# A change to a kernel

A Trainium2 kernel in raw Bass. Each change is traced through the code before it is run; then its result is given, and at the end why.

## The inputs

From the reference program:

~~~python
D_MODEL = 1024
BATCH = 1
SEQ = 256
DEPTH = 1
EPS = 1e-6
A_GROUPS = 8
A_GROUP_DIM = D_MODEL // A_GROUPS
A_WIDTH = A_GROUPS * A_GROUP_DIM
CHUNK = 128
B_HEADS = 8
B_HEAD_DIM = D_MODEL // 16
B_V_DIM = 2 * B_HEAD_DIM
QK_WIDTH = B_HEADS * 2 * B_HEAD_DIM
B_WIDTH = B_HEADS * B_V_DIM
Q_BLOCK = 128
IN_COLS = 2 * A_WIDTH + 2 * QK_WIDTH + B_WIDTH
N_GROUPS = 4
EXPERTS_PER_GROUP = 8
N_EXPERTS = N_GROUPS * EXPERTS_PER_GROUP
TOP_K = 2
D_EXPERT = D_MODEL // 4
MOE_BLOCK = 128
DEPTH_2 = 2
GRID_W = 64
CTX_LEN = 256
HEAD_DIM = 64
ATTN_W = D_MODEL // 2
N_Q_HEADS = ATTN_W // HEAD_DIM
N_KV_HEADS = N_Q_HEADS // 4
Q_PER_KV = N_Q_HEADS // N_KV_HEADS
KV_W = N_KV_HEADS * HEAD_DIM
POOL_W = D_MODEL // 4
POOL_WINDOWS = (2, 4, 8, 16)
N_POOL_GROUPS = len(POOL_WINDOWS)
POOL_GROUP_W = POOL_W // N_POOL_GROUPS
FFT_W = D_MODEL // 4
N_FFT_GROUPS = 4
FFT_GROUP_W = FFT_W // N_FFT_GROUPS
MIX_W = ATTN_W + POOL_W + FFT_W
IN_W = ATTN_W + 2 * KV_W + POOL_W + FFT_W
def setup_inputs(seed=0):
    out = dict(first_inputs(seed))
    for name, value in second_inputs(seed + 1).items():
        if name != "x":
            out[name + "_2"] = value
    return out
def setup_inputs(seed=0):
    import zlib
    import numpy as np
    out = dict(_drawn_inputs(seed))
    spreads = {}
    factors = {'v_norm_g': 14.325,
     'b_s': 8.96,
     'q_norm_g': 4.628,
     'k_norm_g': 3.259,
     'lambda_k1': 8.0,
     'lambda_q2': 8.0,
     'sub_norm_g': 12.29,
     'b_gate': 3.435,
     'b_rg': 31.397,
     'b_re': 17.588,
     'ctx_2': 4.879,
     'ada_b_2': 18.107,
     'q_gain_2': 40.918,
     'k_gain_2': 37.606,
     'pool_scale_2': 28.456,
     'norm2_g': 3.868,
     'c_ctx_2': 3.094,
     'ffn1_w_gu_2': 3.885,
     'ffn1_w_down_2': 3.96,
     'fft_w_2': 3.798,
     'ffn2_w_gu_2': 3.929,
     'ffn2_w_down_2': 3.912}
    for name, (base, spread) in spreads.items():
        noise = np.random.default_rng([zlib.crc32(name.encode()), seed]).standard_normal(out[name].shape)
        drawn = base * np.exp(spread * noise) if base else spread * noise
        out[name] = __import__('jax').numpy.asarray(drawn.astype(out[name].dtype))
    for name, factor in factors.items():
        out[name] = (out[name] * factor).astype(out[name].dtype)
    return out
~~~

## The kernel

This version passes the check below. Parts that the changes do not touch are left out, as marked.

~~~python
import math
from collections import Counter
from contextlib import ExitStack
from concourse import mybir
F32 = mybir.dt.float32
F32R = mybir.dt.float32r
ACT = mybir.ActivationFunctionType
ALU = mybir.AluOpType
AX = mybir.AxisListType.X
P = 128
D = 1024
KT = D // P
S = 256
TB = S // P
# ... lines 15 to 17 left out
N_GROUPS, PER_GROUP = 4, 8
N_EXPERTS = N_GROUPS * PER_GROUP
# ... lines 20 to 24 left out
ADA_W = 512
ADA_GROUPS = [ADA_W] * 4 + [ADA_W // 2]
ADA_UNITS = len(ADA_GROUPS) * KT
CT_W = 32
COL_TILES = P // CT_W
HD = 64
# ... lines 31 to 36 left out
N1, N2, BG, VG, CV, PS, FG, SN, QN, KN, QG2, KG2, N_COLS = 0, 8, 16, 32, 40, 56, 60, 68, 69, 70, 71, 73, 75
IDENT, MEAN_D, MEAN_P, MEAN_HD, ROT, DUP0, DUP1, DFT_C, DFT_S, N_MATS = range(10)
# ... lines 39 to 56 left out
class Tally:
# ... lines 58 to 63 left out
    def next(self, key, by=1):
        self.n[key] += by
        return self.at(key)
# ... lines 67 to 79 left out
    return next((p for p in range(pos - 1, -1, -1) if copy_slot(p) == copy_slot(pos)), None)
def build(nc, a, out):
    ctx = ExitStack()
    with ctx:
# ... lines 84 to 94 left out
        XC = sb("XC", [P, KT, 2 * S])
# ... lines 96 to 101 left out
        T = [sb(f"T{i}", [P, 512]) for i in range(6)]
        SQ = T[4:6]
        ACC = T[4]
        union_of = {"R0": cursor[0]}
        R = [sb(f"R{i}", [P, 512]) for i in range(2)]
        MATS = sb("MATS", [P, N_MATS, P])
        WR = sb("WR", [P, KT, N_GROUPS + N_EXPERTS])
        BR = sb("BR", [P, N_GROUPS + N_EXPERTS])
        PT = sb("PT", [P, N_COLS])
# ... lines 111 to 117 left out
        EPSC = sb("EPSC", [P, 1])
        SM, SM2 = sb("SM", [P, 32]), sb("SM2", [P, 32])
        SM3 = sb("SM3", [P, 16])
# ... lines 121 to 124 left out
        MH, ML = at(0, "MH", [P, KT, S], F32R), at(8, "ML", [P, KT, S], F32R)
# ... lines 126 to 141 left out
        def in_raw(name, slot, offset, shape, dt=F32):
            n = 4
            for d in shape[1:]:
                n *= d
            assert offset + n <= 4 * CHUNK
# ... lines 147 to 153 stand in the diff
        A12 = in_raw("A12", 3, 3584, [P, 2, TB, N_EXPERTS])
        ASUM = in_raw("ASUM", 3, 4096, [P, TB, N_EXPERTS])
        GM = in_raw("GM", 3, 4352, [P, TB, N_EXPERTS])
        GP = in_raw("GP", 3, 4608, [P, 2 * TB, N_EXPERTS])
        V4 = in_raw("V4", 3, 5120, [P, 4, TB])
# ... lines 159 to 169 left out
        JUNK = R[1][:, 0:S]
        YH, YL = HI[1][:, 0:D], HI[1][:, D:2 * D]
        HFC = at(0, "HFC", [P, KT, S])
# ... lines 173 to 178 stand in the diff
        HI.append(at(75, "HI2", [P, CHUNK], F32R))
# ... lines 180 to 196 left out
        ADW[0] += [at(64 + 8 * i, f"ADW{i}", [P, KT, S])[:] for i in range(2)]
# ... lines 198 to 204 stand in the diff
        raw_loaded = [sem(f"raw_loaded{i}") for i in range(RAW_SLOTS)]
# ... lines 206 to 212 left out
        names = (
            "xa_loaded xb_loaded gain_loaded ident_loaded ctx_loaded rows_loaded ws_loaded mats_loaded misc_loaded mix_consts_loaded "
            "tables_loaded out_stored "
            "gain_done params_done xn_done x_done ws_done stats_done z_done scores_done probT_done pv_done "
            "logits_done tok_done rank_done base_done rows_done first_done second_done main_done turn_done y_done "
            "gate_done acc_done part_done rot_done dup_done pool_done "
# ... lines 219 to 225 stand in the diff
            "o_ready gate_ready exp4_ready exp2_ready tok_ready rows_ready first_ready sil_ready yhigh_ready silu_ready hf_ready q_copied kd_ready v_ready pf_ready pm_ready "
            "ab_ready ft_ready mix_hi outb_ready "
            "pool_step ws_masked pwb_zero acc_ready").split()
        E = {n: sem(n) for n in names}
        dma_total = Counter()
        def mat(i):
            return MATS[:, i, :]
        def bank2(b):
            return B[b][:].rearrange("p (a n) -> p a n", a=2)
        def pair(x, j):
            return x[:, 2 * j:2 * j + 2, :].rearrange("p a n -> p (a n)")
        def attention_pairs(l):
            pairs = [(h, P * i, 0, 2 * S) for h in range(0, 8, 2) for i in range(TB)]
            if l + 1 < LAYERS:
                pairs += [(h, S + P * i, S, S) for h in range(0, 8, 2) for i in range(TB)]
# ... lines 241 to 247 stand in the diff
        MIX_GROUPS = ((0, 1, 2), (3, 4))
        def group(unit):
            return unit // ADA_UNITS, unit % ADA_UNITS // KT, unit % KT
# ... lines 251 to 272 left out
        def bc(x, dim, shape):
            return x.unsqueeze(dim).to_broadcast(shape)
        block = ctx.enter_context(nc.Block())
        @block.sync
        def _(sp):
# ... lines 278 to 324 left out
            def into(block, e):
                s = block % 4
                sp.dma_start(W13[s][:, 0], w1[:, e, :, :]).then_inc(w13_loaded[s], 16)
                sp.dma_start(W13[s][:, 1], w3[:, e, :, :]).then_inc(w13_loaded[s], 16)
            def out_of(block, e):
                s = block % 4
                sp.dma_start(W2T[s][:], w2[:, e, :, :]).then_inc(w2_loaded[s], 16)
            for c in range(4):
# ... lines 333 to 336 left out
                if c == 0:
                    sp.wait_ge(E["sc_read"], 2 * TB * HEADS)
                    sp.dma_start(MT[:], a["moe_tables"]).then_inc(E["tables_loaded"], 16)
                elif c == 1:
                    sp.wait_ge(E["pv_done"], HEADS)
                    sp.wait_ge(E["ya_ready"], 8)
                    into(0, 0)
                elif c == 2:
                    sp.wait_ge(E["zb_ready"], KT // 2)
                    into(1, 1)
            for c in range(4):
# ... lines 348 to 356 stand in the diff
            out_of(2, 2)
            out_of(3, 3)
            expert = list(range(N_EXPERTS))
            for i in range(2, PAIRS):
                blocks = [b for b in (2 * i, 2 * i + 1) if b < BLOCKS]
                if blocks[-1] >= N_EXPERTS and len(expert) == N_EXPERTS:
                    sp.wait_ge(E["eid_ready"], 1)
                    expert += [sp.value_load(EIDI[0:1, j:j + 1], min_val=0, max_val=N_EXPERTS - 1) for j in range(EXTRA)]
                sp.wait_ge(E["main_done"], i - 1)
                for b in blocks:
                    into(b, expert[b])
                sp.wait_ge(E["y_done"], 2 * (i - 1))
                for b in blocks:
                    out_of(b, expert[b])
            sp.wait_ge(E["y_done"], 2 * (PAIRS - 1))
# ... lines 372 to 378 left out
            for j in range(4):
                half, blk = j // 2, j % 2
                cols = slice(half * D // 2, (half + 1) * D // 2)
                sp.wait_ge(E["outb_ready"], j + 1)
                sp.dma_start(out[0, blk * P:(blk + 1) * P, cols], OUTB[:, blk, cols]).then_inc(E["out_stored"], 16)
            sp.wait_ge(E["out_stored"], 64)
        @block.gpsimd
        def _(pool):
            t = Tally(pool)
# ... lines 388 to 408 stand in the diff
                ins = nc.gpsimd.tensor_tensor(acc if first else sq, x, x, ALU.mult)
                if not first:
# ... lines 411 to 421 stand in the diff
                for k in range(EVEN):
                    pool.wait_ge(E["x_ready"], t.next("x_ready"))
                    ins = square_into(k, 0, sets * S, k == 0)
                    if k < EVEN - 1:
                        link(ins)
                ins.then_inc(E["acc_ready"], 1)
                t.n["x_ready"] += sets * (KT - EVEN)
            def even_squares_in_turn():
                for k in range(4):
                    pool.wait_ge(E["x_ready"], t.next("x_ready"))
                    link(square_into(k, 0, 2 * S, k == 0))
                for v in range(2):
                    for k in range(4, EVEN):
                        pool.wait_ge(E["x_ready"], t.next("x_ready"))
# ... lines 436 to 438 left out
                    ins.then_inc(E["acc_ready"], 1)
# ... lines 440 to 443 left out
            def ada_weights(n0, n1, fresh=None):
                for n in range(n0, n1):
                    l, g, k = group(n)
                    place, c0, w = n % 4, COL_TILES * sum(ADA_GROUPS[:g]), ADA_GROUPS[g] * COL_TILES
                    if fresh and n - n0 == 2:
                        fresh()
                    if n >= 4:
                        pool.wait_ge(ada_used[place], n // 4)
                    rows = a["ada_w_2"][l][k * P:(k + 1) * P, c0:c0 + w]
                    pool.dma_start(ADW[l][place][:, 0:w // S, :], rows.rearrange("p (b n) -> p b n", n=S))\
                        .then_inc(ada_loaded[place], 16)
# ... lines 455 to 457 left out
            def yb_used():
# ... lines 459 to 465 left out
            pool.dma_start(BR[:, 0:N_GROUPS], a["b_rg"][0].partition_broadcast(P)).then_inc(E["misc_loaded"], 16)
            pool.dma_start(BR[:, N_GROUPS:], a["b_re"][0].partition_broadcast(P)).then_inc(E["misc_loaded"], 16)
# ... lines 468 to 474 left out
            pool.wait_ge(E["ws_loaded"], 16)
# ... lines 476 to 485 stand in the diff
            pool.dma_start(TRIG[:], a["trig"]).then_inc(E["mix_consts_loaded"], 16)
# ... lines 487 to 490 left out
            for l in range(LAYERS):
                for g in range(4):
                    p0 = HD * (g % 2)
                    pool.dma_start(PWB[p0:p0 + HD, l, g // 2, p0:p0 + HD], a["pool_w_2"][l, g])\
                        .then_inc(E["mix_consts_loaded"], 16)
            dma_total["mix"] = 16 * (4 + 4 * LAYERS)
            t.n["x_ready"] += KT // 2
            after_ffn(2)
            pool.wait_ge(E["pf_ready"], 4)
            ada_weights(ADA_UNITS, ADA_UNITS + 3 * KT)
            even_squares_in_turn()
# ... lines 502 to 504 left out
            ada_weights(ADA_UNITS + 3 * KT, 2 * ADA_UNITS)
# ... lines 506 to 508 left out
        def _(ve):
            t = Tally(ve)
            V = nc.vector
            def link(ins):
                ins.then_inc(E["vec_step"], 1)
                ve.wait_ge(E["vec_step"], t.next("vec_step"))
            def got(name):
                ve.wait_ge(E[name], t.next(name))
            def products():
                s, n = t.use()
                ve.wait_ge(slot_used[s], n)
            def prep(words=CHUNK):
                s = t.take()
                ve.wait_ge(hi_done[s], t.next(f"split{s}"))
# ... lines 523 to 527 left out
            def rstd(r):
                got("std_ready")
                link(V.reciprocal(r, r))
# ... lines 531 to 563 left out
            V.tensor_scalar(GQ[:, 1:2], PT[:, SN:SN + 1], 1.0 - LAM_INIT, None, ALU.mult).then_inc(E["params_ready"], 1)
            def ada_read(l, g):
                w = ADA_GROUPS[g] // P
                m0 = COL_TILES * sum(ADA_GROUPS[:g]) // P
                got("ada_done")
                for j0, j1, factor in ((0, 2, 0.5), (2, 4, 1.0)) if g == 1 else ((0, 4, 0.5 if g == 4 else 1.0),):
                    tiles = slice(m0 + w * j0, m0 + w * j1)
                    o = B[7][:, 2 * w * j0:2 * w * j1].rearrange("p (m v) -> p m v", v=2)
                    ins = V.scalar_tensor_tensor(MOD[:, l, tiles, :], o, factor,
                                                 bc(ADB[:, l, tiles], 2, [P, w * (j1 - j0), 2]), ALU.mult, ALU.add)
                ins.then_inc(E["mod_read"], 1)
            for c in range(12):
                prep()
                t.use()
                if 1 <= c <= 8:
                    r = R[(c - 1) % 2][:]
                    rstd(r)
                    gain = GQ[:, 0:1] if c - 1 < 4 else PT[:, KN:KN + 1]
                    V.scalar_tensor_tensor(pair(QK, c - 1), pair(QK, c - 1), gain, r, ALU.mult, ALU.mult)\
# ... lines 583 to 588 stand in the diff
            got("lam_exps")
            link(V.tensor_tensor(SM[:, 4:5], SM[:, 3:4], SM[:, 2:3], ALU.subtract))
            link(V.tensor_scalar(SM[:, 5:6], SM[:, 4:5], -LAM_INIT, None, ALU.add))
            neg_lam = SM[:, 5:6]
            ss = SM[:, 8:24].rearrange("p (b g) -> p b g", b=TB)
            for h in range(HEADS):
                sc = SC[h % 2]
                got("scores_done")
                for i in range(TB):
# ... lines 598 to 600 left out
                    for c in range(2):
                        V.scalar_tensor_tensor(sc[i][:, c, :], ND[:, i, 0:nk], 2.0 ** -(h + 1), B[c][:, P * i:P * i + nk],
                                               ALU.mult, ALU.add).then_inc(E["sc_read"], 1)
                        t.next("sc_read")
                    ve.wait_ge(E["sc_read"], t.at("sc_read"))
# ... lines 606 to 609 left out
                ve.wait_ge(E["exp_ready"], t.next("exp_ready", TB))
# ... lines 611 to 623 left out
                if h < 4:
# ... lines 625 to 627 left out
                    sq = T[2][:].rearrange("p (b n) -> p b n", b=TB)
# ... lines 629 to 654 left out
                else:
# ... lines 656 to 658 left out
                    ve.wait_ge(E["ya_ready"], 2 * j + 1)
# ... lines 660 to 667 left out
            for j in range(4):
# ... lines 669 to 678 left out
                    V.tensor_tensor(T[4 + n][:], B[b + 2 + n][:], gates[n][:], ALU.mult).then_inc(E["up_read"], 1)
# ... lines 680 to 696 stand in the diff
                n = 1
                for d in dims:
                    n *= d
                x = RT[:, i, 0:TB * n].rearrange("p (b n) -> p b n", b=TB)
                return x.rearrange("p b (g j) -> p b g j", g=dims[0]) if len(dims) == 2 else x
            def last(x, n):
# ... lines 703 to 709 stand in the diff
            el = logits[:, :, N_GROUPS:].rearrange("p b (g j) -> p b g j", g=N_GROUPS)
            m, s4, gate, kmax = (SM2[:, 8 + 2 * i:10 + 2 * i].unsqueeze(2) for i in range(4))
            def first_max(x, is_max, n, desc, key):
                link(V.tensor_tensor(key, is_max, bc(desc, 1, [P, TB, n]), ALU.mult))
# ... lines 714 to 717 left out
            V.tensor_tensor(d4, gl, last(m, 4), ALU.subtract).then_inc(E["top_ready"], 1)
            ve.wait_ge(E["top_ready"], 1)
# ... lines 720 to 731 left out
            ve.wait_ge(E["m2_ready"], 1)
            link(V.tensor_tensor(key8, rest, last(m, 8), ALU.is_equal))
            first_max(oh2, key8, 8, DESC[:, N_GROUPS:], key8)
            for c, oh in enumerate((oh1, oh2)):
                for b in range(TB):
                    ins = V.tensor_tensor(A12[:, c, b, :].rearrange("p (g j) -> p g j", g=N_GROUPS),
                                          bc(oh[:, b, :], 1, [P, 4, 8]), bc(oh4[:, b, :], 2, [P, 4, 8]), ALU.mult)
            link(ins)
            V.tensor_tensor(ASUM[:], A12[:, 0], A12[:, 1], ALU.add).then_inc(E["assign_ready"], 1)
            def low(i):
                blk, half = i // 2, i % 2
# ... lines 743 to 750 stand in the diff
            ve.wait_ge(E["tables_loaded"], 16)
            count = B[2][0:N_EXPERTS, 0:2]
# ... lines 753 to 756 left out
            V.tensor_copy(NBB[:], NB[:, 0:1].to_broadcast([N_EXPERTS, P])).then_inc(E["extra_ready"], 1)
# ... lines 758 to 779 left out
            V.tensor_reduce(V4[:, 0:2, :].rearrange("p q b -> p (q b)"), GP[:], AX, ALU.add).then_inc(E["slot_ready"], 1)
# ... lines 781 to 799 left out
            def unselect(i):
                slot = MT[:, MT_SLOT + i:MT_SLOT + i + 1]
                link(V.tensor_scalar(EQT, GBC[:, 0, :], slot, None, ALU.is_equal))
                V.scalar_tensor_tensor(SELT[i % 2][:], GBC[:, 1, :], slot, EQT, ALU.is_equal, ALU.add)\
                    .then_inc(E["selt_ready"], 1)
            def gathered(d, half, b):
                got("second_done")
                V.tensor_copy(HTS[d % 2][:, 4 * half + 2:4 * half + 4, :], bank2(b)).then_inc(E["second_ready"], 1)
            def low(l, shift, k, v, h):
                got("hf_ready")
                cols = slice(v * S, (v + 1) * S)
                V.scalar_tensor_tensor(hL[:, k, cols], h, MOD[:, l, shift * KT + k, v:v + 1],
                                       hH[:, k, cols].bitcast(F32), ALU.add, ALU.subtract).then_inc(E["h_ready"], 1)
            def norm(l, shift, scale, v, first, beside):
# ... lines 814 to 817 left out
                for k in range(KT + 2):
                    if k < KT:
                        V.scalar_tensor_tensor(HF[:, k, :], XC[:, k, cols], MOD[:, l, scale * KT + k, v:v + 1],
                                               R[0][:, cols], ALU.mult, ALU.mult).then_inc(E["xn_ready"], 1)
                    if k >= 2:
                        low(l, shift, k - 2, v, HF[:, k - 2, :])
# ... lines 824 to 829 stand in the diff
                                      bc(V4[:, :, b], 2, [P, 4, P]), ALU.mult)
            ins.then_inc(E["diag_ready"], 1)
# ... lines 832 to 836 left out
            V.tensor_scalar(EIDI[:], EIDS[:], float(N_EXPERTS - 1), None, ALU.min).then_inc(E["eid_ready"], 1)
# ... lines 838 to 842 left out
            for i in range(PAIRS):
# ... lines 844 to 866 left out
                    slot_weight(i + 1)
# ... lines 868 to 874 stand in the diff
                                               ALU.mult, ALU.mult).then_inc(E["xn_ready"], 1)
            got("acc_done")
            for j in range(4):
                x = XC[:, 2 * j:2 * j + 2, 0:S]
                V.tensor_tensor(x, x, bank2(4 + j), ALU.add).then_inc(E["x_ready"], 1)
            prep()
            norm(0, 0, 1, 0, [], {})
            def residual(l, gate, m, b, halves):
# ... lines 883 to 886 left out
                ins.then_inc(E["x_ready"], 1)
# ... lines 888 to 1028 left out
        def _(act):
            t = Tally(act)
            A = nc.scalar
            def got(name):
                act.wait_ge(E[name], t.next(name))
# ... lines 1034 to 1043 left out
            def prep(words=CHUNK):
                s = take()
                A.activation(HI[t.hi[s]][:, :words], RAW[s][:, :words], ACT.Copy).then_inc(hi_done[s], 1)
# ... lines 1047 to 1057 stand in the diff
            def to_features():
                for v in (1, 0):
# ... lines 1060 to 1064 left out
            A.activation(XN[:, 0, :], XS[:, 0, 0, :], ACT.Square, accum_out=SM2[:, TB:TB + 1]).then_inc(E["xs_ready"], 1)
# ... lines 1066 to 1069 left out
            A.activation(XN[:, 0, :], XS[:, 0, 0, :], ACT.Copy, scale=SM2[:, 0:1]).then_inc(E["xr_ready"], 1)
# ... lines 1071 to 1079 left out
            def ada_copy(l, g):
                last = l * ADA_UNITS + (g + 1) * KT - 1
                act.wait_ge(ada_used[last % 4], last // 4 + 1)
                A.activation(ADT[l][g][:, 0:ADA_GROUPS[g]], B[6][:, 0:ADA_GROUPS[g]], ACT.Copy).then_inc(E["ada_copied"], 1)
# ... lines 1084 to 1116 left out
            for h in range(HEADS):
                if h >= 1:
                    head_probs(h - 1)
                for i in range(TB):
                    got("max_ready")
                    for c in range(2):
                        col = 8 * (h % 2) + 4 * i + c
                        ins = A.activation(SC[h % 2][i][:, c, :], SC[h % 2][i][:, c, :], ACT.Exp,
                                           bias=SM3[:, col + 2:col + 3], accum_out=SM2[:, col:col + 1])
# ... lines 1126 to 1151 left out
            act.wait_ge(E["yb_ready"], 2)
            root(B[7][:], R[1][:])
            for j in range(4):
                if j == 1:
                    act.wait_ge(E["yb_ready"], 4)
# ... lines 1157 to 1169 left out
                    t.use()
# ... lines 1171 to 1192 stand in the diff
            def high(l, shift, k, v, h):
                got("xn_ready")
                A.activation(hH[:, k, v * S:(v + 1) * S], h, ACT.Identity, bias=MOD[:, l, shift * KT + k, v:v + 1])\
# ... lines 1196 to 1199 left out
            def gathered(d, half, b):
                got("first_done")
                A.activation(HTS[d % 2][:, 4 * half:4 * half + 2, :], bank2(b), ACT.Copy).then_inc(E["first_ready"], 1)
            for half in range(2):
                gathered(0, half, 2 + 2 * half)
            got("rows_done")
# ... lines 1206 to 1212 stand in the diff
                A.activation(SIL, B[0][:, 0:S], ACT.Silu).then_inc(E["sil_ready"], 1)
# ... lines 1214 to 1224 left out
            for j in range(4):
                got("x_ready")
                A.activation(T[2 + j][:].rearrange("p (a n) -> p a n", a=2), XC[:, 2 * j:2 * j + 2, 0:S], ACT.Square).then_inc(E["sq_ready"], 1)
# ... lines 1228 to 1265 left out
            def mixers(l):
# ... lines 1267 to 1320 left out
                for u in range(len(pairs) + 2):
                    if u < len(pairs):
                        h, q0, k0, nk = pairs[u]
                        got("max_ready")
                        for c in range(2):
                            i = (2 * u + c) % 4
                            A.activation(PROBS[i][:, :nk], B[SCORE_BANKS[(2 * u + c) % 3]][:, :nk], ACT.Exp,
                                         bias=SM[:, 12 + i:13 + i], scale=HD ** -0.5, accum_out=SM2[:, i:i + 1])\
# ... lines 1329 to 1362 left out
        def _(pe):
            t = Tally(pe)
            mm = nc.tensor.matmul
            release = {}
            def got(name):
                pe.wait_ge(E[name], t.next(name))
            def claim(b, reader, count=None):
                if b in release:
                    name, n = release[b]
                    pe.wait_ge(E[name], n)
                release[b] = (reader, count or t.next(reader))
# ... lines 1374 to 1386 left out
            def features(s, col, o, xh, xl, n, wait=None):
                wh, wl = slot(s, k=KT)
                for k in range(KT):
                    if wait:
                        wait(k)
                    ins = exact(o, wh[:, k, col:col + P], wl[:, k, col:col + P], xh[:, k, :n], xl[:, k, :n],
                                k == 0, k == KT - 1)
                return ins
            def tokens(s, block, o, col=0, w=256):
                wh, wl = slot(s, k=KT)
                rows = slice(P * block, P * (block + 1))
                for k in range(KT):
# ... lines 1399 to 1410 stand in the diff
                if acc:
                    got("acc_ready")
                mm(o, mat(MEAN_D), ACC[:, v * S:(v + 1) * S], start=True, stop=False)
# ... lines 1414 to 1416 left out
                ins.then_inc(E["stats_done"], 1)
# ... lines 1418 to 1426 left out
            def stats(m, i, b, n=512):
                claim(b, "std_ready")
                got("sq_ready")
                mm(B[b][:, :n], mat(m), SQ[i % 2][:, :n], start=True, stop=True).then_inc(E["stats_done"], 1)
# ... lines 1431 to 1468 left out
            def ada_finish(l, g):
                got("ada_copied")
                claim(7, "mod_read")
                w = ADA_GROUPS[g] // P
                o = B[7][:, 0:8 * w].rearrange("p (j c v) -> p j c v", j=COL_TILES, c=w)
                for c in range(w):
                    ins = mm(o[:, :, c, :], ADT[l][g][:, c * P:(c + 1) * P], ASEL[:].rearrange("p (j v) -> p j v", v=2),
                             start=True, stop=True)
                ins.then_inc(E["ada_done"], 1)
            def ada(count):
                for n in range(t.n["unit"], t.n["unit"] + count):
                    l, g, k = group(n)
                    if k == 0:
                        claim(6, "ada_copied", l * len(ADA_GROUPS) + g + 1)
                    place, b = n % 4, ADA_GROUPS[g] // S
                    pe.wait_ge(ada_loaded[place], 16 * (n // 4 + 1))
                    for j in range(COL_TILES):
                        ins = mm(bank2(6)[CT_W * j:CT_W * (j + 1), 0:b, :], CS[:, k, :], ADW[l][place][:, b * j:b * (j + 1), :],
                                 start=(k == 0), stop=(k == KT - 1))
                    ins.then_inc(ada_used[place], 1)
                t.n["unit"] += count
# ... lines 1490 to 1574 left out
            for j in range(4):
                b = 4 * (j % 2)
                for n in range(4):
# ... lines 1578 to 1581 left out
                    if j == 0 and n == 3:
                        pe.wait_ge(E["yb_ready"], 4)
                    xh, xl = ((hH, hL), (hH, hL), (YAH, YAL), (YBH, YBL))[n]
                    for m in range(2):
# ... lines 1586 to 1616 stand in the diff
            claim(1, "slot_ready", 1)
            claim(2, "extra_ready", 1)
            upper, ones = MT[:, MT_UPPER:MT_UPPER + P], MT[:, MT_ONES:MT_ONES + P]
            mm(B[1][:, 0:N_EXPERTS], upper, ASUM[:, 0, :], start=True, stop=True)
            mm(B[1][:, N_EXPERTS:2 * N_EXPERTS], ones, ASUM[:, 0, :], start=True, stop=False)
            mm(B[1][:, N_EXPERTS:2 * N_EXPERTS], upper, ASUM[:, 1, :], start=False, stop=True)
            for b in range(TB):
                ins = mm(B[2][0:N_EXPERTS, 0:2], ASUM[:, b, :], ONE[:], start=(b == 0), stop=(b == TB - 1))
            ins.then_inc(E["rank_done"], 1)
            got("extra_ready")
# ... lines 1627 to 1632 stand in the diff
                    claim(b, reader, 2 * d + half + 1)
                    for k in range(2):
                        tile = 4 * half + 2 * part + k
                        for blk in range(TB):
# ... lines 1637 to 1640 left out
            def scatter(i):
                pe.wait_ge(E["ylow_ready"], 2 * (i + 1))
                pe.wait_ge(E["selt_ready"], i + 1)
                for m in range(KT):
                    if i == 0 and m % 2 == 0:
                        claim(4 + m // 2, "x_ready")
                    for x, src in enumerate((YH, YL)):
                        ins = mm(bank2(4 + m // 2)[:, m % 2, :], src[:, m * P:(m + 1) * P], SELT[i % 2][:],
                                 start=(i == 0 and m % 2 == 0 and x == 0), stop=(i == PAIRS - 1 and m % 2 == 1 and x == 1),
                                 skip_group_check=True)
                return ins
            pe.wait_ge(E["low_ready"], 4)
            pe.wait_ge(E["sel_ready"], 1)
            gather(0, 0, (2, 3))
            gather(0, 1, (4, 5))
            pe.wait_ge(E["diag_ready"], 1)
            for b in range(TB):
                claim(ROW_BANKS[b], "rows_ready", b + 1)
                ins = mm(B[ROW_BANKS[b]][:], ones, DIAG[b][:], start=True, stop=True)
            ins.then_inc(E["rows_done"], 1)
# ... lines 1661 to 1669 stand in the diff
                if i % 2 == 0 and i > 0:
# ... lines 1671 to 1688 left out
                if d < DOUBLES:
                    pe.wait_ge(E["sel_ready"], d + 1)
# ... lines 1691 to 1708 left out
            def into_ffn(order, stat):
# ... lines 1710 to 1713 left out
                for i, v in enumerate(order):
                    for j in range(2):
# ... lines 1716 to 1718 left out
                        for which in range(2):
# ... lines 1720 to 1724 left out
                            fresh = None
                            if b == 0:
                                def fresh(k, i=i):
                                    pe.wait_ge(E["h_ready"], base + KT * i + k + 1)
# ... lines 1729 to 1771 left out
            def mixers(l):
# ... lines 1773 to 1777 left out
                for v in range(sets):
                    for c in range(2):
# ... lines 1780 to 1782 left out
                        for m in range(2):
# ... lines 1784 to 1788 left out
                            fresh = None
                            if b == 0:
                                def fresh(k, v=v):
                                    pe.wait_ge(E["h_ready"], base + KT * v + k + 1)
# ... lines 1793 to 1814 left out
                def pooled(p):
                    for s in range(sets):
                        b = MIX_BANKS[s]
                        claim(b, "pm_ready")
                        for blk in range(TB):
                            for g in range(2):
                                c0 = p * P + HD * g
# ... lines 1822 to 1952 left out
            for j in range(4):
                side, blk = j // 2, j % 2
# ... lines 1955 to 2033 left out
    got = run_bass_kernel_spmd(nc, [given], core_ids=[0])
    return got.results[0]["out"]
~~~

## The check

Each version is built for the chip and then run in the instruction-level simulator with its race detector on. The run must end, and the outputs must be finite and agree with the reference within bounds. A version can fail by a data race, a semaphore race, a deadlock, NaN or inf, wrong values, a read of memory that it has not written, or a refusal by the build. The simulator fills memory that was never written with NaN and refuses most reads of bytes that still belong to an earlier tile.

## Change 1, to the kernel above

~~~diff
--- before.py
+++ after.py
@@ -147,7 +147,6 @@
             return nc.alloc_sbuf_tensor_at(name, shape, dt, offset=raw_at + 4 * CHUNK * slot + offset)
         W2T = [in_raw(f"W2T{i}", i, 0, [P, 2, D]) for i in range(2)]
         W2T += [at(64 + 8 * i, f"W2T{2 + i}", [P, 2, D]) for i in range(2)]
-        HF2 = in_raw("HF2", 2, 0, [P, KT, S])
         GBC = in_raw("GBC", 2, 0, [P, 4, S])
         SEL = [in_raw(f"SEL{i}", 2, 4096 + 2048 * i, [P, TB, 2 * SLOTS], F32R) for i in range(2)]
         RT = in_raw("RT", 3, 0, [P, 12, 2 * 36])
@@ -173,6 +172,10 @@
         SIL, HID = T[0][:, 0:S], T[0][:, S:2 * S]
         HIDT, EQT = T[1][:, 0:2 * SLOTS], T[1][:, S:2 * S]
         DIAG = [T[0], T[1]]
+        GDIAG = [T[0][:].rearrange("p (k n) -> p k n", k=4), T[1][:].rearrange("p (k n) -> p k n", k=4)]
+        SQX = [T[3], T[5]]
+        RTOK = SM3[:, 0:TB]
+        CACC = R[0][:, S:]
         EQ = T[3][:].rearrange("p (b n) -> p b n", b=TB)
         aH, aL = at(0, "aH", [P, FT_HALF, 2 * S], F32R), at(22, "aL", [P, FT_HALF, 2 * S], F32R)
         HF = at(45, "HF", [P, KT, S])
@@ -198,7 +201,7 @@
         HTH, HTL = hH[:, :, 0:S], hL[:, :, 0:S]
         HTS = [h[:, :, S:2 * S] for h in HF32]
         ADT1 = at(73, "ADT1", [P, ADA_W])
-        ADT = [[T[2], T[5], T[5], T[2], T[2]], [ADT1] * len(ADA_GROUPS)]
+        ADT = [[T[2], T[5], T[5], T[4], T[2]], [ADT1] * len(ADA_GROUPS)]
         SC = [[T[0][:, 2 * P * i:2 * P * (i + 1)].rearrange("p (c n) -> p c n", c=2),
                T[(1, 4)[i]][:].rearrange("p (c n) -> p c n", c=2)] for i in range(2)]
         B = [ctx.enter_context(nc.psum_tensor(f"B{i}", [P, 512], F32)) for i in range(8)]
@@ -219,7 +222,7 @@
             "pwb_done fftab_done fft_done yf_done fin_done ada_done "
             "vec_step gain_ready xr_ready params_ready mod_read var_ready r_ready h_ready qk_ready vb_ready va_ready zb_ready ya_ready yb_ready "
             "lam_sums sc_read max_ready prob_ready up_read merged_ready logits_read top_ready m2_ready "
-            "h2_ready assign_ready low_ready extra_ready slot_ready eid_ready diag_ready sel_ready selt_ready "
+            "gdiag_ready rtok_ready assign_ready low_ready extra_ready slot_ready eid_ready diag_ready sel_ready selt_ready "
             "mid_ready second_ready turned_ready ylow_ready "
             "gated hid_ready x_ready xn_ready qn_ready q_ready mix_ready hf_done "
             "xs_ready ada_copied cs_ready x_copied wst_ready sq_ready std_ready va_copied lam_exps exp_ready probT_ready "
@@ -241,7 +244,7 @@
             return pairs
         X_BANKS = (6, 7, 1)
         MIX_BANKS = (0, 5)
-        TOK_BANKS, ROW_BANKS = (3, 4, 5, 0), (1, 6)
+        TOK_BANKS, ROW_BANKS = (3, 4, 5, 7), (1, 6)
         SCORE_BANKS, PROBS = (0, 1, 5), (T[0], T[1], T[4], T[5])
         ADA_CHUNKS = range(8, 12)
         HEAD_UNITS = (3, 3, 2, 0, 2, 2, 2, 2)
@@ -348,9 +351,10 @@
                 columns(a["w_out"][0], 256 * c)
             sp.wait_ge(E["up_read"], 8)
             into(2, 2)
-            sp.wait_ge(E["x_ready"], 4)
+            sp.wait_ge(E["x_ready"], 2)
             out_of(0, 0)
             out_of(1, 1)
+            sp.wait_ge(E["x_ready"], 4)
             into(3, 3)
             sp.wait_ge(ada_used[2], ADA_UNITS // 4)
             sp.wait_ge(ada_used[3], ADA_UNITS // 4)
@@ -388,21 +392,6 @@
             def link(ins):
                 ins.then_inc(E["pool_step"], 1)
                 pool.wait_ge(E["pool_step"], t.next("pool_step"))
-            def squares(tiles, n, fresh, c0=0):
-                for k in range(tiles):
-                    fresh(k)
-                    x = XC[:, k, c0:c0 + n]
-                    acc, sq = ACC[:, c0:c0 + n], R[1][:, c0:c0 + n]
-                    ins = nc.gpsimd.tensor_tensor(acc if k == 0 else sq, x, x, ALU.mult)
-                    if k > 0:
-                        link(ins)
-                        ins = nc.gpsimd.tensor_tensor(acc, acc, sq, ALU.add)
-                    if k < tiles - 1:
-                        link(ins)
-                ins.then_inc(E["acc_ready"], 1)
-            def by_pair(k):
-                if k % 2 == 0:
-                    pool.wait_ge(E["x_ready"], t.next("x_ready"))
             def square_into(k, c0, n, first):
                 x = XC[:, k, c0:c0 + n]
                 acc, sq = ACC[:, c0:c0 + n], R[1][:, c0:c0 + n]
@@ -411,11 +400,14 @@
                     link(ins)
                     ins = nc.gpsimd.tensor_tensor(acc, acc, sq, ALU.add)
                 return ins
-            def squares(tiles, fresh, c0):
-                for k in range(tiles):
-                    fresh(k)
-                    ins = square_into(k, c0, S, k == 0)
-                    if k < tiles - 1:
+            def context_squares():
+                for k in range(KT):
+                    x, sq = XC[:, k, S:], R[1][:, S:]
+                    ins = nc.gpsimd.tensor_tensor(CACC if k == 0 else sq, x, x, ALU.mult)
+                    if k > 0:
+                        link(ins)
+                        ins = nc.gpsimd.tensor_tensor(CACC, CACC, sq, ALU.add)
+                    if k < KT - 1:
                         link(ins)
                 ins.then_inc(E["acc_ready"], 1)
             def even_squares(sets):
@@ -476,10 +468,9 @@
             nc.gpsimd.affine_select(out=WS[:], in_=WS[:], compare_op=ALU.is_ge, fill=0.0, base=0,
                                     pattern=[[0, KT], [-1, P]], channel_multiplier=1).then_inc(E["ws_masked"], 1)
             ada_weights(0, 3 * KT, inputs_used)
-            ada_weights(3 * KT, ADA_UNITS - 4, yb_used)
-            squares(KT - 1, by_pair, 0)
-            ada_weights(ADA_UNITS - 4, ADA_UNITS)
-            squares(KT, lambda k: None, S)
+            pool.wait_ge(E["yb_ready"], 4)
+            context_squares()
+            ada_weights(3 * KT, ADA_UNITS, yb_used)
             pool.wait_ge(E["acc_done"], 1)
             pool.dma_start(POOL[:], a["pool_mix"]).then_inc(E["mix_consts_loaded"], 16)
             pool.dma_start(DFT[:], a["dft"]).then_inc(E["mix_consts_loaded"], 16)
@@ -583,6 +574,7 @@
                         .then_inc(E["qk_ready"], 1)
             ve.wait_ge(E["misc_loaded"], dma_total["misc"])
             lv = LV[:].rearrange("p (a b) d -> p a b d", b=2)
+            V.tensor_tensor(WR[:], WR[:], bc(PT[:, N2:N2 + KT], 2, [P, KT, N_GROUPS + N_EXPERTS]), ALU.mult)
             prod = T[1][:, 0:2 * HD].rearrange("p (a d) -> p a d", a=2)
             link(V.tensor_tensor(prod, lv[:, :, 0, :], lv[:, :, 1, :], ALU.mult))
             V.tensor_reduce(SM[:, 0:2], prod, AX, ALU.add).then_inc(E["lam_sums"], 1)
@@ -680,17 +672,18 @@
                 ve.wait_ge(E["up_read"], 2 * (j + 1))
                 link(V.tensor_tensor(T[4][:], T[4][:], T[5][:], ALU.add))
                 split(pair(MH, j), pair(ML, j), T[4][:], "merged_ready")
+            for i in range(2):
+                V.tensor_tensor(GDIAG[i], bc(mat(IDENT), 1, [P, 4, P]), bc(PT[:, N2 + 4 * i:N2 + 4 * i + 4], 2, [P, 4, P]),
+                                ALU.mult).then_inc(E["gdiag_ready"], 1)
             for j in range(4):
                 if j < 3:
                     prep()
                 products()
                 x = XC[:, 2 * j:2 * j + 2, 0:S]
-                V.tensor_tensor(x, x, bank2(j), ALU.add).then_inc(E["x_ready"], 1)
-            rstd(R[0][:, :S])
-            for k in range(KT):
-                V.scalar_tensor_tensor(HF2[:, k, :], XC[:, k, 0:S], PT[:, N2 + k:N2 + k + 1], R[0][:, :S],
-                                       ALU.mult, ALU.mult).then_inc(E["h2_ready"], 1)
-            ada_read(0, 3)
+                V.tensor_tensor(x, x, bank2(j % 2), ALU.add).then_inc(E["x_ready"], 1)
+            ve.wait_ge(E["std_ready"], t.next("std_ready", 2))
+            V.reciprocal(RTOK, RTOK).then_inc(E["rtok_ready"], 1)
+            ve.wait_ge(E["rtok_ready"], 1)
             got("logits_done")
             NR = N_GROUPS + N_EXPERTS
             def rt(i, *dims):
@@ -703,7 +696,8 @@
                 return x.to_broadcast([P, TB, n])
             logits = rt(0, NR)
             for b in range(TB):
-                ins = V.tensor_tensor(logits[:, b, :], B[1 + b][:, 0:NR], BR[:], ALU.add)
+                ins = V.scalar_tensor_tensor(logits[:, b, :], B[2][:, NR * b:NR * (b + 1)], RTOK[:, b:b + 1], BR[:],
+                                             ALU.mult, ALU.add)
             ins.then_inc(E["logits_read"], 1)
             ve.wait_ge(E["logits_read"], 1)
             gl = logits[:, :, 0:N_GROUPS]
@@ -743,8 +737,8 @@
                 got("tok_ready")
                 v = "p (j k) -> p k j"
                 dst = slice(P * blk + HD * half, P * blk + HD * (half + 1))
-                V.tensor_tensor(HTL[:, :, dst], B[TOK_BANKS[i]][:].rearrange(v, k=KT), HTH[:, :, dst].bitcast(F32),
-                                ALU.subtract).then_inc(E["low_ready"], 1)
+                V.scalar_tensor_tensor(HTL[:, :, dst], B[TOK_BANKS[i]][:].rearrange(v, k=KT), RTOK[:, blk:blk + 1],
+                                       HTH[:, :, dst].bitcast(F32), ALU.mult, ALU.subtract).then_inc(E["low_ready"], 1)
             low(0)
             low(1)
             got("rank_done")
@@ -824,6 +818,7 @@
                     for p in beside.get(k, ()):
                         p()
             select(0)
+            ada_read(0, 3)
             ident = mat(IDENT)
             for b in range(TB):
                 ins = V.tensor_tensor(DIAG[b][:].rearrange("p (q n) -> p q n", q=4), bc(ident, 1, [P, 4, P]),
@@ -868,7 +863,7 @@
                 if i % 2 and d + 1 < DOUBLES:
                     select(d + 1)
                 if i == 0:
-                    rstd(R[1][:, S:])
+                    link(V.reciprocal(R[1][:, S:], R[1][:, S:]))
                 if i == PAIRS - 2:
                     for k in range(KT):
                         V.scalar_tensor_tensor(HFC[:, k, :], XC[:, k, S:], MOD[:, 0, KT + k, 1:2], R[1][:, S:],
@@ -1047,11 +1042,6 @@
             def root(mean, r):
                 got("stats_done")
                 A.activation(r, mean, ACT.Sqrt, bias=EPSC[:]).then_inc(E["std_ready"], 1)
-            def last_square(n, residuals):
-                t.n["x_ready"] += residuals
-                act.wait_ge(E["x_ready"], t.n["x_ready"])
-                A.activation(SQ[1][:, :n], XC[:, KT - 1, :n], ACT.Square).then_inc(E["sq_ready"], 1)
-                root(B[0][:, :n], R[0][:, :n])
             act.dma_start(MATS[:, IDENT, :], a["mats"][:, IDENT, :]).then_inc(E["ident_loaded"], 16)
             act.dma_start(gain[1], gain[0]).then_inc(E["gain_loaded"], 16)
             act.dma_start(MATS[:, IDENT + 1:, :], a["mats"][:, IDENT + 1:, :]).then_inc(E["mats_loaded"], 16)
@@ -1171,22 +1161,28 @@
             for j in range(4):
                 if j < 3:
                     prep()
+                else:
+                    root(B[0][:, S:], R[1][:, S:])
                 t.use()
-            ada_copy(0, 3)
-            def by_pair(k):
-                if k % 2 == 0:
-                    got("x_ready")
-            last_square(S, KT // 2)
+                got("x_ready")
+                A.activation(SQX[j % 2][:].rearrange("p (a n) -> p a n", a=2), XC[:, 2 * j:2 * j + 2, 0:S], ACT.Square)\
+                    .then_inc(E["sq_ready"], 1)
+            NR = N_GROUPS + N_EXPERTS
+            got("stats_done")
+            A.activation(RTOK, B[2][:, 2 * NR:2 * NR + 2 * TB].rearrange("p (b c) -> p b c", b=TB)[:, :, 0], ACT.Sqrt,
+                         bias=EPSC[:]).then_inc(E["std_ready"], 1)
             def rt(i, n):
                 return RT[:, i, 0:TB * n]
-            got("top_ready")
-            A.activation(rt(2, 4), rt(1, 4), ACT.Exp).then_inc(E["exp4_ready"], 1)
+            act.wait_ge(E["rtok_ready"], 1)
             got("tok_done")
             for i in range(4):
                 blk, half = i // 2, i % 2
                 A.activation(HTH[:, :, P * blk + HD * half:P * blk + HD * (half + 1)],
-                             B[TOK_BANKS[i]][:].rearrange("p (j k) -> p k j", k=KT), ACT.Copy)\
+                             B[TOK_BANKS[i]][:].rearrange("p (j k) -> p k j", k=KT), ACT.Copy, scale=RTOK[:, blk:blk + 1])\
                     .then_inc(E["tok_ready"], 1)
+            ada_copy(0, 3)
+            got("top_ready")
+            A.activation(rt(2, 4), rt(1, 4), ACT.Exp).then_inc(E["exp4_ready"], 1)
             got("m2_ready")
             A.activation(SM2[:, 16:18], SM2[:, 8:10], ACT.Exp).then_inc(E["exp2_ready"], 1)
             ada_copy(0, 4)
@@ -1206,7 +1202,6 @@
             for b in range(TB):
                 A.activation(GBC[:, :, P * b:P * (b + 1)], B[ROW_BANKS[b]][:].rearrange("p (q n) -> p q n", q=4), ACT.Copy)\
                     .then_inc(E["rows_ready"], 1)
-            root(B[0][:, S:], R[1][:, S:])
             for i in range(PAIRS):
                 d = i // 2 + 1
                 got("main_done")
@@ -1399,12 +1394,6 @@
                     ins = exact(o, hH[:, k, rows], hL[:, k, rows], wh[:, k, col:col + w], wl[:, k, col:col + w],
                                 k == 0, k == KT - 1)
                 return ins
-            def mean_of_sums(n):
-                claim(0, "std_ready")
-                got("acc_ready")
-                mm(B[0][:, :n], mat(MEAN_D), ACC[:, :n], start=True, stop=False)
-                got("sq_ready")
-                mm(B[0][:, :n], mat(MEAN_D), SQ[1][:, :n], start=False, stop=True).then_inc(E["stats_done"], 1)
             def mean_of_half(v, b, acc, sq):
                 claim(b, "std_ready")
                 o = B[b][:, v * S:(v + 1) * S]
@@ -1586,31 +1575,50 @@
                         ins = features(s, m * P, bank2(b + n)[:, m, :], xh, xl, S)
                     used(ins, s)
             pe.wait_ge(E["merged_ready"], 4)
+            NR = N_GROUPS + N_EXPERTS
+            def routed(j):
+                pe.wait_ge(E["x_ready"], j + 1)
+                if j == 0:
+                    claim(2, "logits_read", 1)
+                    pe.wait_ge(E["gdiag_ready"], 2)
+                for k in (2 * j, 2 * j + 1):
+                    for blk in range(TB):
+                        ins = mm(B[2][:, NR * blk:NR * (blk + 1)], XC[:, k, blk * P:(blk + 1) * P], WR[:, k, :],
+                                 start=(k == 0 and blk == 0), stop=(k == KT - 1), skip_group_check=True)
+                if j == 3:
+                    ins.then_inc(E["logits_done"], 1)
+                got("sq_ready")
+                for m in range(2):
+                    for blk in range(TB):
+                        c0 = 2 * NR + 2 * blk
+                        ins = mm(B[2][:, c0:c0 + 2], SQX[j % 2][:, m * S + blk * P:m * S + (blk + 1) * P], mat(MEAN_D)[:, 0:2],
+                                 start=False, stop=(j == 3 and m == 1), skip_group_check=True)
+                if j == 3:
+                    t.next("std_ready")
+                    ins.then_inc(E["stats_done"], 1)
+                for k in (2 * j, 2 * j + 1):
+                    for blk in range(TB):
+                        i = 2 * blk + k // 4
+                        if k % 4 == 0:
+                            claim(TOK_BANKS[i], "low_ready", i + 1)
+                        ins = mm(B[TOK_BANKS[i]][:, (k % 4) * P:(k % 4 + 1) * P], XC[:, k, blk * P:(blk + 1) * P],
+                                 GDIAG[k // 4][:, k % 4, :], start=True, stop=True)
+                if j == 3:
+                    ins.then_inc(E["tok_done"], 1)
             for j in range(4):
                 s = chunk()
-                claim(j, "x_ready")
+                claim(j % 2, "x_ready")
                 for m in range(2):
-                    ins = features(s, m * P, bank2(j)[:, m, :], MH, ML, S)
+                    ins = features(s, m * P, bank2(j % 2)[:, m, :], MH, ML, S)
                 used(ins, s)
+                if j == 2:
+                    claim(0, "std_ready")
+                    got("acc_ready")
+                    mm(B[0][:, S:], mat(MEAN_D), CACC, start=True, stop=True).then_inc(E["stats_done"], 1)
                 ada(2)
-            mean_of_sums(S)
-            ada_finish(0, 3)
-            ada(4)
-            claim(1, "logits_read")
-            claim(2, "logits_read", 1)
-            NR = N_GROUPS + N_EXPERTS
-            for k in range(KT):
-                got("h2_ready")
-                for blk in range(TB):
-                    ins = mm(B[1 + blk][:, 0:NR], HF2[:, k, blk * P:(blk + 1) * P], WR[:, k, :],
-                             start=(k == 0), stop=(k == KT - 1))
-            ins.then_inc(E["logits_done"], 1)
-            for i, b in enumerate(TOK_BANKS):
-                claim(b, "low_ready", i + 1)
-                for k in range(4):
-                    ins = nc.tensor.transpose(B[b][:, k * P:(k + 1) * P],
-                                              HF2[:, 4 * (i % 2) + k, (i // 2) * P:(i // 2 + 1) * P], mat(IDENT))
-            ins.then_inc(E["tok_done"], 1)
+                if j > 0:
+                    routed(j - 1)
+            routed(3)
             ada(4)
             pe.wait_ge(E["tables_loaded"], 16)
             got("assign_ready")
@@ -1627,6 +1635,8 @@
             claim(0, "eid_ready", 1)
             mm(B[0][:, 0:2 * N_EXPERTS], NBB[:], MT[0:N_EXPERTS, MT_TRI:MT_TRI + 2 * N_EXPERTS], start=True, stop=True)\
                 .then_inc(E["base_done"], 1)
+            ada_finish(0, 3)
+            ada(4)
             def gather(d, half, banks):
                 for part, (b, reader, done) in enumerate(zip(banks, ("first_ready", "second_ready"),
                                                              ("first_done", "second_done"))):
@@ -1661,9 +1671,6 @@
             ada_finish(0, 4)
             pe.wait_ge(E["first_ready"], 2)
             pe.wait_ge(E["second_ready"], 2)
-            claim(0, "std_ready")
-            got("acc_ready")
-            mm(B[0][:, S:], mat(MEAN_D), ACC[:, S:], start=True, stop=True).then_inc(E["stats_done"], 1)
             for i in range(PAIRS):
                 d = i // 2 + 1
                 blocks = (2 * i, min(2 * i + 1, BLOCKS - 1))
~~~

### Trace

1. The diff in order.
 - HF2 is removed from raw slot 2; GBC and SEL stay there.
 - New views: GDIAG over T[0]/T[1], SQX = T[3], T[5], RTOK = SM3[:, 0:2], CACC = R[0][:, 256:512].
 - ADT[0][3] moves from T[2] to T[4].
 - h2_ready is replaced by gdiag_ready and rtok_ready; TOK_BANKS last entry goes 0 to 7.
 - sync: out_of(0), out_of(1) wait x_ready 2; into(3,3) waits 4.
 - gpsimd: context_squares after yb_ready 4, ahead of ada_weights(3*KT, ADA_UNITS, yb_used).
 - vector: WR scaled by N2, GDIAG built, residual from bank2(j % 2), RTOK reciprocal, logits scaled, low scaled, ada_read(0,3) after select(0), bare reciprocal of R[1][:, S:].
 - scalar: context root at j == 3, four SQX squares, RTOK root, scaled HTH, ada_copy(0,3) later.
 - tensor: routed(j) in bank 2, context mean in bank 0, ada_finish(0,3) after base_done.

2. Algebra. Token features are x·g·rstd. WR becomes g·WR, logits are r·(x·WR)+BR, and GDIAG supplies g for the token transpose with r applied by `scale=RTOK[:, blk:blk + 1]`. The low part computes B·r − HTH. `mat(MEAN_D)[:, 0:2]` as moving operand against SQX as stationary gives the token mean in two equal columns; `[:, :, 0]` takes one per block. The result has shape [P, 2], matching RTOK. The algebra agrees.

3. Bank 2 accumulation. NR = 36: logits occupy columns 0:72, means 72:76. Only the first matmul (k=0, blk=0) has start=True, clearing the bank's bits; blk=1 and the mean columns find clear bits and overwrite, then add. The PSUM page of the Trainium skill states that such later groups with disjoint columns are sound. All use 128 output partitions. The stop flag comes on several pieces with skip_group_check; stop has no effect in hardware.

4. The reader of means against later bank 2 writes. stats_done on the last matmul follows every bank 2 write; logits_done is attached earlier, at k=7 blk=1. Does VectorE read logits before the means end? `ve.wait_ge(E["std_ready"], t.next("std_ready", 2))` requires the RTOK root, which got stats_done. So the logits read comes after ScalarE's read completed, and no bank conflict arises. `claim(2, "logits_read", 1)` is then claimed by `claim(2, "extra_ready", 1)`, which waits logits_read 1. Closed.

5. std_ready count. Old: x root then context root, each one rstd. New: context root at j=3, then RTOK root; Vector takes two at once. PE: `claim(0, "std_ready")` advances by one, and `t.next("std_ready")` accounts for the RTOK root. The totals match at two. The later `rstd(R[1][:, S:])` became a plain reciprocal, its wait covered by the doubled one. PE stats_done increments: context first, at j==2 of the PE loop, then routed(3). ScalarE consumes in that order: root(B[0][:, S:]) at j=3, then got for RTOK.

6. Does ScalarE's order deadlock? At j=0 it preps, then `got("x_ready")`, square into T[3]. PE iteration j: chunk j needs prep of the chunk. Before j=0 the preps run ahead as slots; each iteration preps the next chunk. PE j=2 runs features 2, then claims bank 0, acc_ready, mean, then routed(1). routed(1) waits x_ready 2 and sq_ready for j=1. ScalarE at j=3 takes root before square 3, needing stats from PE j=2; that PE step needs x_ready for bank 0 residual j=0 and acc_ready. claim(0) at j=2: the release for bank 0 is bank 0's x_ready from the j=2 features claim, that is x_ready 3. Vector j=2: prep, products, residual; fine. acc_ready: gpsimd after yb_ready 4, earlier. Vector's hi_done at prep comes from ScalarE j=2 prep, which precedes its x_ready wait. Vector j=3 has no prep. No cycle.

7. x_ready numbering. sync waits 2 for out_of(0,1): W2T[0], W2T[1] are raw slots 0 and 1. Are these slots last read as raw? The four final chunks occupy slots in turn, hidden behind t.take(). into(3,3) still waits 4. Chunk raw reads: preps on both engines precede residual j (prep of the next chunk, at j<3). After residual index 1 both... Vector's prep(j=1) precedes its x_ready 2, and waits on hi_done from ScalarE's prep at j=1. So the chunks prepared by then are the first two beyond the first, leaving one raw chunk, prepared at j=2. Columns load in c order; total chunk count 12 (c range in the vector list), +... RAW_SLOTS is in unseen lines. Slot 3 holds RT, slot 2 GBC, and if the last chunk sits in slot 3, chunk in slots 0 and 1 are those at three and two before it: done by x_ready 1 and 2. The last chunk's slot is unprinted; RT is written at slot 3 after all residuals.

8. SQX buffers. T[5] and T[3]: T[4], T[5] hold merge temporaries; merged split finishes before merged_ready 4, which PE waits before the loop, so square j=1 into T[5] follows. T[3]: its gates readers on Vector precede x_ready in program order, completed through up_read and links. Square j=2 overwrites T[3] while routed(0) may be reading it. Does anything order it? ScalarE at j=2 has got x_ready 3. x_ready 3 follows Vector's residual 2, which needs features(2) on PE. PE order: features 0, ada, features 1, ada, routed(0), features 2. Matmuls complete in program order, so routed(0) precedes used at j=2 and T[3] is free. Square j=3: x_ready 4 needs features 3, after routed(1). Closed for both.

9. T[0]/T[1] as GDIAG: written after the merge loop. Gate temporaries in T[0..3]: the gates were read by Vector itself, same engine; up_read and merged waits close those. MATS IDENT and PT are long loaded. SQX reads after; DIAG overwrites T[0] on Vector after `select(0)`: PE readers ended by tok_done, and Vector passed low via tok_ready. HIDT/EQT (T[1]) are later still.

10. ADT[0][3] = T[4]. ACC is T[4] too, but context squares now use CACC. ada_copy(0,3) writes T[4] after HTH copies; ADT[0][4] stays T[2], copied soon after. T[4] readers are split(…) in the merge loop, ended. EQ and T[3] unaffected. ada_read(0,3) reads B[7] after select(0): bank 7 was claimed by TOK_BANKS with `low_ready` 4, then ada_finish claims 7 "mod_read" after waiting low_ready 4. Does Vector reach low(2), low(3) before needing ada_done? Yes, ada_read is after select(0). PE in ada_finish waits ada_copied; ScalarE ada_copy(0,3) waits ada_used from ada(2)·4. Units: HEAD_UNITS sum 16, loop 8 gives group 3 done if 24 precede; `ada(4)` after routed(3) starts group 4: `claim(6, "ada_copied", 5·0+4+1)` waits the group-3 copy via release count 4. ScalarE copies it after tok_done, which precedes that wait. ScalarE does not need PE's ada(4) first: rtok_ready needs Vector, needing std_ready. No cycle.

11. gather(0) and claims. PE `got("extra_ready")` and base_done precede ada_finish; ada(4) needs gpsimd loads: each place waits on ada_used, and the sync ada_used waits are ADA_UNITS/4. into the W2T slots 2,3 share ADW at offset 64; sync waits `ada_used[2] ≥ 10` and `ada_used[3] ≥ 10`, meeting after ada finishing; likely no cycle, though out_of(2) is also behind x_ready 4.
 gpsimd inputs: CACC = R[0][:, S:] is written after yb_ready 4. Who else uses R[0]? Vector's last use: `yb_ready` loops use roots in R[0]/R[1]; yb_ready 4 implies these reads are done, as yb is their product. R[1][:, S:] is scratch, and ScalarE root into R[1][:, S:] follows acc_ready through stats_done. JUNK is R[1][:, 0:S], disjoint. XC[:, k, S:] context was read by the original squares at a time after group 4 loads; its loading is in omitted lines, and yb_used holds its own waits.

12. XC context readiness: to_features (`for v in (1, 0)`) sits before the z stage, so writing XC precedes yb by program order on ScalarE or Vector. Whether the increment orders it rests on the same engine chain through yb_ready.

13. WR scaling: issued after misc_loaded; PT's N2 and WR are from loads in hidden lines. No completion link follows it on the op, but gdiag_ready, on the same in-order Vector queue far later, and intervening links cover PE's read after gdiag_ready 2. LV/lam uses are separate. WR's load: BR is under misc_loaded; WR presumably also, since its loader is not printed. PT is already used for GQ.

14. RTOK = SM3[:, 0:2]. SM3 columns col+2: 8·(h%2)+4i+c+2, so 2,3,6,7,10…; remaining columns 0,1 serve max values of head probs, ended before. HTH destination is hH, which PE reads in z features until merge; tok_done follows those. RTOK write by ScalarE, reciprocal in place on Vector, `link`-like wait at rtok_ready 1, ScalarE waits it. `tok_ready` gating of low follows. Activation scale as [P,1] pointer is legal.

15. Bank 3, 4, 5 token claims: previous releases: bank 3, 4 and 5 from the up/gate loop (up_read for 3, gate_ready for 4 and 5); old residual used banks 0–3, so bank 2 and 3 now release via up_read. Bank 7's earlier release is "mod_read" or up_read, in order. Each k%4 transpose matmul has start=True in a bank with its own columns; nothing accumulates there, so clearing bits is harmless. fp32 GDIAG moving against XC is fp32×fp32.

16. Forecast: every count traced closes. The riskiest new access is SQX reuse at j=2, closed by PE order with `claim`/x_ready 3; next are the early W2T loads and the WR load wait, whose deciding lines are left out. A pass is forecast.

Verdict before the run: it passes the check (chance of passing: 69 in 100).

### Result

The version failed with a data race.

~~~text
RaceCondition: Single-core race (core 0)
WRITE(XC_49) without proper synchronization with prior op READ(XC_49) which is Pool instruction #87, but this WRITE is only synchronized with Pool instructions through #57.
Prior Instruction I-1238 :  PL TensorTensor wait:S[x_ready]>=13 out=[dt.float32@T4_66_set:[[512, 128], [1, 512]]] in=[dt.float32@XC_49_set:[[4096, 128], [1, 512]], dt.float32@XC_49_set:[[4096, 128], [1, 512]]] op=AluOpType.mult  update:S[pool_step]++1
Current Instruction I-2860 : DVE TensorScalarPtr wait:S[slot_used0]>=19 out=[dt.float32@XC_49_set:[[4096, 128], [1, 256]]] in=[dt.float32@B4_set:[[512, 128], [1, 256]], dt.float32@MOD_75_set+32:[[288, 128], [1, 1]], dt.float32@XC_49_set:[[4096, 128], [1, 256]]] op0=AluOpType.mult reverse0=False op1=AluOpType.add reverse1=False apply_transpose=False is_tensor_scalar_addr=False is_scalar_tensor_tensor=True is_tensor_tensor_scan=False negate_second_output=False 
~~~

## Trying a fix

No step of the trace counts Pool's own `x_ready` tally. The message sets Vector's write of an `XC` half, I-2860, which waits on `slot_used0` >= 19 and is synchronized with Pool only through #57, against Pool's 512-column square I-1238, #87, which waits on `x_ready` >= 13. The old `squares(KT - 1, by_pair, 0)` called `t.next("x_ready")` at k = 0, 2, 4, 6, four in all; `context_squares` calls it never. The later `t.n["x_ready"] += KT // 2` counts only the four additions after `acc_done`, so the tally stands at 4 where Vector has posted 8. Every later wait is four low: 13 should be 17, likely the first residual of the second half, the reported write. The skip must count both groups; that line serves, since no Pool wait needs the numbers between.

~~~diff
--- before.py
+++ after.py
@@ -486,5 +486,5 @@
                         .then_inc(E["mix_consts_loaded"], 16)
             dma_total["mix"] = 16 * (4 + 4 * LAYERS)
-            t.n["x_ready"] += KT // 2
+            t.n["x_ready"] += KT
             after_ffn(2)
             pool.wait_ge(E["pf_ready"], 4)
~~~

With `KT` = 8 the tally passes all eight earlier increments, so Pool's reported wait becomes 17 and each later one regains its value from the passing kernel. The counts of `acc_ready`, `sq_ready`, `stats_done` and `std_ready` still match between producers and consumers in the printed lines, and no new wait is added that could close a cycle. The remaining risk is a second fault in left-out code after the reported write, which weighs little. Chance of passing: 90 in 100.

The patched version passed the check.

The run confirms that the restored tally clears the reported race; the patched version was not run on a chip. The patch cures the fault and gives up no part of the change, only premature squares. Ending `context_squares` with `t.n["x_ready"] += KT // 2` would serve too. "Vector has posted 8" overstates: after `pool.wait_ge(E["acc_done"], 1)`, the last four may still be due. The second-half reading guesses at left-out lines, which the run does not settle.

## Why change 1 failed

The deciding rule is in the code: Pool's wait values on `x_ready` come from its own running tally, not from the semaphore. Before the change, the steps in `by_pair` kept that tally level with Vector's increments, so a square of new XC waited for its own residual. A chip would be harmed: the Trainium skill's overview page says engines run independently and synchronise only by semaphores, so Pool could sum squares of old XC values (not run).

The trace in hindsight. No step counted Pool's `x_ready` tally. Step 7, "x_ready numbering", examined only the sync queue's waits of 2 and 4. Step 11 treated `context_squares()` as a question of buffers, and step 1 listed no wait lost with the removed `by_pair`. Step 16's "every count traced closes" therefore left out the count that failed, and the patched version passed once that count was restored.

Step 7 also reached "done by x_ready 1 and 2" for slots 0 and 1 only on an "if" about the last chunk's slot, which it did not establish. Step 14's statement that SM3 columns 0 and 1 "serve max values" was not shown by the quoted column arithmetic. Neither is tied to the failure.

To carry over. When a change adds, removes or moves waits that step a per-engine tally, recount that tally on that engine against all increments up to its next use, including bulk lines such as `t.n["x_ready"] += KT // 2`.
